# A change to a kernel

A Trainium2 kernel in raw Bass. Each change is traced through the code before it is run; then its result is given, and at the end why.

## The inputs

From the reference program:

~~~python
D_MODEL = 1024
BATCH = 1
SEQ = 256
DEPTH = 2
N_META = 16
N_EVEN = (DEPTH + 1) // 2
N_ODD = DEPTH // 2
EPS = 1e-6
CONV_CH = D_MODEL // 2
CONV_WIDTH = 31
SB_HEADS = 8
SB_HEAD_DIM = 64
SB_WIDTH = SB_HEADS * SB_HEAD_DIM
Q_BLOCK = 128
EVEN_IN = 2 * CONV_CH + 3 * SB_WIDTH
EVEN_MIX = CONV_CH + SB_WIDTH
LRU_WIDTH = 1408
LRU_BLOCKS = 16
LRU_BLOCK_DIM = LRU_WIDTH // LRU_BLOCKS
LRU_CONV_WIDTH = 4
LRU_C = 8.0
D_FF = 2688
N_EXPERTS = 8
TOP_K = 2
D_FF_EXPERT = 3584
kernel_name = 'hybrid_conv_stickbreak_rglru_moe'
_drawn_inputs = setup_inputs
def setup_inputs(seed: int = 0) -> dict:
    key = jax.random.key(seed)
    ks = list(jax.random.split(key, 40))
    D = D_MODEL
    PE, PO = N_EVEN, N_ODD
    def nrm(k, shape, scale):
        return scale * jax.random.normal(k, shape, jnp.float32)
    def gain(k, shape):
        return 1.0 + 0.05 * jax.random.normal(k, shape, jnp.float32)
    u = jax.random.uniform(ks[26], (PO, LRU_WIDTH), jnp.float32, 0.9, 0.999)
    p = u ** (1.0 / LRU_C)
    lru_lambda = jnp.log(p) - jnp.log1p(-p)
    return {
        'x': nrm(ks[0], (BATCH, SEQ, D), 1.0),
        'meta_tokens': nrm(ks[1], (N_META, D), 1.0),
        'mix_norm_even': gain(ks[2], (PE, D)),
        'w_in_even': nrm(ks[3], (PE, D, EVEN_IN), D ** -0.5),
        'conv_w': nrm(ks[4], (PE, CONV_WIDTH, CONV_CH), CONV_WIDTH ** -0.5),
        'conv_b': nrm(ks[5], (PE, CONV_CH), 0.01),
        'conv_ln_g': gain(ks[6], (PE, CONV_CH)),
        'conv_ln_b': nrm(ks[7], (PE, CONV_CH), 0.01),
        'q_norm_g': gain(ks[8], (PE, SB_HEAD_DIM)),
        'k_norm_g': gain(ks[9], (PE, SB_HEAD_DIM)),
        'w_out_even': nrm(ks[10], (PE, EVEN_MIX, D), EVEN_MIX ** -0.5),
        'ffn_norm_even': gain(ks[11], (PE, D)),
        'ffn_w_gate': nrm(ks[12], (PE, D, D_FF), D ** -0.5),
        'ffn_w_up': nrm(ks[13], (PE, D, D_FF), D ** -0.5),
        'ffn_w_down': nrm(ks[14], (PE, D_FF, D), D_FF ** -0.5),
        'mix_norm_odd': gain(ks[15], (PO, D)),
        'w_in_odd': nrm(ks[16], (PO, D, 2 * LRU_WIDTH), D ** -0.5),
        'lru_conv_w': nrm(ks[17], (PO, LRU_CONV_WIDTH, LRU_WIDTH), LRU_CONV_WIDTH ** -0.5),
        'lru_conv_b': nrm(ks[18], (PO, LRU_WIDTH), 0.01),
        'gate_r_w': nrm(ks[19], (PO, LRU_BLOCKS, LRU_BLOCK_DIM, LRU_BLOCK_DIM), LRU_BLOCK_DIM ** -0.5),
        'gate_r_b': nrm(ks[20], (PO, LRU_WIDTH), 0.01),
        'gate_i_w': nrm(ks[21], (PO, LRU_BLOCKS, LRU_BLOCK_DIM, LRU_BLOCK_DIM), LRU_BLOCK_DIM ** -0.5),
        'gate_i_b': nrm(ks[22], (PO, LRU_WIDTH), 0.01),
        'lru_lambda': lru_lambda,
        'w_out_odd': nrm(ks[23], (PO, LRU_WIDTH, D), LRU_WIDTH ** -0.5),
        'ffn_norm_odd': gain(ks[24], (PO, D)),
        'router_w': nrm(ks[25], (PO, D, N_EXPERTS), D ** -0.5),
        'moe_w_gate': nrm(ks[27], (PO, N_EXPERTS, D, D_FF_EXPERT), D ** -0.5),
        'moe_w_up': nrm(ks[28], (PO, N_EXPERTS, D, D_FF_EXPERT), D ** -0.5),
        'moe_w_down': nrm(ks[29], (PO, N_EXPERTS, D_FF_EXPERT, D), D_FF_EXPERT ** -0.5),
    }
def setup_inputs(seed=0):
    import zlib
    import numpy as np
    out = dict(_drawn_inputs(seed))
    spreads = {}
    factors = {'conv_ln_b': 3.759, 'q_norm_g': 2.806, 'gate_r_b': 31.391, 'gate_i_b': 8.0}
    for name, (base, spread) in spreads.items():
        noise = np.random.default_rng([zlib.crc32(name.encode()), seed]).standard_normal(out[name].shape)
        drawn = base * np.exp(spread * noise) if base else spread * noise
        out[name] = __import__('jax').numpy.asarray(drawn.astype(out[name].dtype))
    for name, factor in factors.items():
        out[name] = (out[name] * factor).astype(out[name].dtype)
    return out
~~~

## The kernel

This version passes the check below. Parts that the changes do not touch are left out, as marked.

~~~python
import numpy as np
import concourse.bass as bass
from concourse import mybir
from contextlib import ExitStack
F32 = mybir.dt.float32
F32R = mybir.dt.float32r
I32 = mybir.dt.int32
ALU = mybir.AluOpType
ACT = mybir.ActivationFunctionType
AX = mybir.AxisListType
D = 1024
SEQ = 256
META = 16
T = SEQ + META
KD = D // 128
EPS = 1e-6
# ... lines 17 to 25 left out
KL = LRU // 128
# ... lines 27 to 37 left out
for _name, _n in (("mix_norm_even", KD), ("ffn_norm_even", KD), ("mix_norm_odd", KD), ("conv_w", CONV_W * CT),
                  ("conv_b", CT), ("ln_g", CT), ("ln_b", CT), ("q_g", 1), ("k_g", 1), ("lru_conv_w", LRU_CONV * KL),
                  ("lru_conv_b", KL), ("r_b", KL), ("i_b", KL), ("lam", KL), ("router", KD * NE)):
# ... lines 41 to 84 left out
BAND_UNITS = [[m for m in (2 * j, 2 * j + 1) if m < KL] for j in range((KL + 1) // 2)]
BAND_TILES = [(m, g, i) for ms in BAND_UNITS for m in ms for g in range(2) for i in band_inputs(m)]
def unit_table():
# ... lines 88 to 109 left out
    for ms in BAND_UNITS:
        n = sum(2 * len(band_inputs(m)) for m in ms)
# ... lines 112 to 121 left out
U_FFN2 = U_FFN1 + 2 * ((KF + 1) // 2)
U_IN_O = U_FFN2 + 12
U_BAND = U_IN_O + (KL + 1) // 2
U_GELU = U_BAND + len(BAND_UNITS)
U_OUT_O = U_GELU + (KL + 1) // 2
U_MOE = U_OUT_O + (KL + 1) // 2
assert U_MOE == len(UNITS)
CONV_PE = CT - 1
CONV_EARLY, CONV_PER_UNIT, CONV_PER_PAIR = 8, 10, 6
CONV_ORDER = [(s, c) for s in range(12) for c in range(2)]
CONV_ORDER += [x for s in range(12) for x in ((2 * s, 2), (12 + s, 0), (2 * s + 1, 2), (12 + s, 1))]
CONV_ORDER += [(s, c) for s in range(24, CONV_W) for c in range(CONV_PE)]
assert sorted(CONV_ORDER) == [(s, c) for s in range(CONV_W) for c in range(CONV_PE)]
PAD = CONV_W - 1
RAW = 7
MOE_RAW = 14
HI = 6
WIDTH = 2048
PER_ITEM = 3 * sum(WIDTHS) * D // (128 * WIDTH)
assert PER_ITEM % MOE_RAW == 0 and PER_ITEM % HI == 0
MAX_EXTRA = 4
ITEMS = NE + MAX_EXTRA + 1
LAG = 5
# ... lines 145 to 154 stand in the diff
    return sum(2 * n_units(x) for x in range(s)) + sum(n_units(x) for x in range(s - 1))
def u_unit(s):
    return g_unit(s) + n_units(s)
def d_unit(s):
    return g_unit(s + 1) + 2 * n_units(s + 1) if s < STEPS - 1 else PER_ITEM - n_units(s)
def nth(i, n, c):
    if isinstance(i, tuple):
        return i[0] * (2 * n) + (n * i[1] + c)
    return n * i + c
def of_large(b, n, c):
    return b[0] * n + (n * b[1] + c)
def after_item(i, d):
    return (i[0], i[1] + d) if isinstance(i, tuple) else i + d
def trunk_kernel(nc, a, out):
    base = [(nc.sbuf_base + 63) // 64 * 64]
    ctx = ExitStack()
    def sb(name, shape, dt=F32):
        n = 4
        for s in shape[1:]:
            n *= s
        t = nc.alloc_sbuf_tensor_at(name, shape, dt, offset=base[0])
        base[0] += (n + 31) // 32 * 32
        return t
    with ctx:
        raw = [sb(f"raw{i}", [128, WIDTH]) for i in range(RAW)]
        base[0] -= RAW * 4 * WIDTH
        raw_lo = [sb(f"raw_lo{i}", [128, WIDTH], F32R) for i in range(RAW)]
        whi = [sb(f"whi{i}", [128, WIDTH], F32R) for i in range(HI)]
# ... lines 183 to 189 stand in the diff
        sp_t = sb("sp_t", [128, 4, KL])
        lam_end = base[0]
        router_g = sb("router_g", [128, KD, NE])
        top = base[0]
        h = sb("h", [128, KD, T])
        hn_top = base[0]
        hn_hi = sb("hn_hi", [128, KD, T], F32R)
        hn_lo = sb("hn_lo", [128, KD, T], F32R)
        scr = sb("scr", [128, KD, T])
        rs = sb("rs", [128, 2, T])
        phase = base[0]
        mix_hi = sb("mix_hi", [128, KD, T], F32R)
        mix_lo = sb("mix_lo", [128, KD, T], F32R)
        qf = sb("qf", [128, CT, T])
        kf = sb("kf", [128, CT, T])
        vf = sb("vf", [128, 3, 512])
        uin = sb("uin", [128, CT, T])
        cacc = sb("cacc", [128, CT, T])
        sg = sb("sg", [128, 2, T])
        upad_hi = sb("upad_hi", [128, PAD + T], F32R)
        upad_lo = sb("upad_lo", [128, PAD + T], F32R)
        tap_hi = sb("tap_hi", [128, CONV_W], F32R)
        tap_lo = sb("tap_lo", [128, CONV_W])
        zm = sb("zm", [128, 2, 2, NS])
        lx = sb("lx", [128, 2, 2, NS])
        ll = sb("ll", [128, 2, 2, NS])
        ww = sb("ww", [128, 2, 2, NS])
        e_end = base[0]
        base[0] = phase
        hid_hi = sb("hid_hi", [128, KF, T], F32R)
        hid_lo = sb("hid_lo", [128, KF, T], F32R)
        fsg = sb("fsg", [128, 2, T])
        fh = sb("fh", [128, 2, T])
        fgs = sb("fgs", [128, 2, T])
        gain_k = sb("gain_k", [128, KD])
        f_end = base[0]
        base[0] = phase
        xb_hi = sb("xb_hi", [128, KL, T], F32R)
        xb_lo = sb("xb_lo", [128, KL, T], F32R)
        over_xb = base[0]
        xc = sb("xc", [128, KL, T])
        base[0] -= 4 * KL * T
        gg = sb("gg", [128, KL, SEQ])
        base[0] += 4 * KL * (T - SEQ)
        rg = sb("rg", [128, KL, T])
        ig = sb("ig", [128, KL, T])
        xn = sb("xn", [128, 2, T])
        tt = sb("tt", [128, KL, T])
        o_end = base[0]
        tt_end = hn_top + 4 * KL * T
        base[0] = hn_top + 2 * 4 * KD * T
        h_tok = sb("h_tok", [128, 2, D])
        base[0] = top + 4 * KD * T
        acc = sb("acc", [128, 2, D])
        sel_m = sb("sel_m", [128, 2, CHUNK])
        sel_t = sb("sel_t", [128, 2 * CHUNK])
        cmpa = sb("cmpa", [128, 2 * NE, NE])
        cmpb = sb("cmpb", [128, 2 * NE, NE])
        assert base[0] <= tt_end
        base[0] = tt_end
        gain = sb("gain", [128, D])
        assert base[0] <= hn_top + 2 * 4 * KD * T
        xs = sb("xs", [128, 2, D])
        xe_hi = sb("xe_hi", [128, KD, CHUNK], F32R)
        xe_lo = sb("xe_lo", [128, KD, CHUNK], F32R)
        base[0] -= 2 * 4 * KD * CHUNK
        xe_f = sb("xe_f", [128, KD, SMALL])
        base[0] += 2 * 4 * KD * CHUNK - 4 * KD * SMALL
        turn_top = base[0]
        ht_hi = sb("ht_hi", [128, 1024], F32R)
        ht_lo = sb("ht_lo", [128, 1024], F32R)
        base[0] -= 2 * 4 * 1024
        ht_f = sb("ht_f", [128, 512])
# ... lines 263 to 270 left out
        gates = sb("gates", [128, 2, NE])
# ... lines 272 to 289 left out
        sq = sb("sq", [128, D])
        base[0] = top
        silu = sb("silu", [128, 1024])
        hb = sb("hb", [128, 1024])
        assert base[0] <= hn_top
        base[0] = nc.sbuf_usable_end // 32 * 32 - 7 * 4 * WIDTH
        assert m_end <= base[0] and over_xb <= base[0] + 4 * WIDTH, (m_end, over_xb, base[0])
        over_xb_raw = sb("over_xb_raw", [128, WIDTH])
        over_gates_raw = [sb(f"over_gates_raw{i}", [128, WIDTH]) for i in range(6)]
        base[0] -= 7 * 4 * WIDTH
        over_xb_lo = sb("over_xb_lo", [128, WIDTH], F32R)
        over_gates_lo = [sb(f"over_gates_lo{i}", [128, WIDTH], F32R) for i in range(6)]
        moe_raw = over_gates_raw + [raw[(U_MOE + j) % RAW] for j in range(RAW)] + [over_xb_raw]
        moe_raw_lo = over_gates_lo + [raw_lo[(U_MOE + j) % RAW] for j in range(RAW)] + [over_xb_lo]
        assert max(e_end, f_end, o_end) <= nc.sbuf_usable_end, (top, e_end, f_end, o_end, m_end)
        P = ctx.enter_context(nc.psum_tensor("P", [128, 8, 512], F32))
        def cst(name):
            o, n = CON[name]
            return con[:, o:o + n]
        def v(name, i=0, n=1):
            o = VEC[name][0] + i
            return vec[:, o:o + n]
        def sem(name):
            return ctx.enter_context(nc.semaphore(name))
# ... lines 314 to 320 stand in the diff
        turned_h, h_tok_ready = sem("turned_h"), sem("h_tok_ready")
        hi_ready = sem("hi_ready")
        lo_ready = sem("lo_ready")
        unit_used = sem("unit_used")
        sq_ready, ss_ready, root_ready, nf_ready, nhi_ready, norm_ready = (
            sem(n) for n in ("sq_ready", "ss_ready", "root_ready", "nf_ready", "nhi_ready", "norm_ready"))
        dve_step = sem("dve_step")
        act_step = sem("act_step")
        sig_ready = sem("sig_ready")
        uin_ready = sem("uin_ready")
        conv_step = sem("conv_step")
        pad_set, tap_hi_ready, tap_lo_ready, upad_hi_ready, upad_lo_ready, conv_copied = (
            sem(n) for n in ("pad_set", "tap_hi_ready", "tap_lo_ready", "upad_hi_ready", "upad_lo_ready", "conv_copied"))
        qk_copied = sem("qk_copied")
        qk_squared = sem("qk_squared")
        v_copied = sem("v_copied")
        qk_ss, qk_root, qk_normed = (sem(n) for n in ("qk_ss", "qk_root", "qk_normed"))
        z_done, zm_ready, ln_ready, l_ready, r_done, wz_ready, wexp_ready, w_ready, pv_done = (
            sem(n) for n in ("z_done", "zm_ready", "ln_ready", "l_ready", "r_done", "wz_ready", "wexp_ready",
                             "w_ready", "pv_done"))
        attn_hi, attn_lo = sem("attn_hi"), sem("attn_lo")
        mean_done, xc_ready, xsq_ready, var_done, var_root, ln_scaled, ln_silu, ln_hi, ln_lo = (
            sem(n) for n in ("mean_done", "xc_ready", "xsq_ready", "var_done", "var_root", "ln_scaled",
                             "ln_silu", "ln_hi", "ln_lo"))
        added_e = sem("added_e")
        ffn_silu, ffn_h, ffn_hi, ffn_lo, added_f = (sem(n) for n in ("ffn_silu", "ffn_h", "ffn_hi", "ffn_lo", "added_f"))
        ffn_scaled, ffn_up, xn_ready, gelu_scaled = (
            sem(n) for n in ("ffn_scaled", "ffn_up", "xn_ready", "gelu_scaled"))
# ... lines 349 to 356 stand in the diff
        out_half, xt_done, xt_act, xt_dve, logits_done, lmax_ready, lexp_ready, chosen_ready, slots_done, counted, pos_ready, head_ready = (
            sem(n) for n in ("out_half", "xt_done", "xt_act", "xt_dve", "logits_done", "lmax_ready", "lexp_ready",
                             "chosen_ready", "slots_done", "counted", "pos_ready", "head_ready"))
        gathered_half, xe_hi_half, xe_half = sem("gathered_half"), sem("xe_hi_half"), sem("xe_half")
        sel_ready, gathered, xe_hi_ready, xe_ready = (sem(n) for n in ("sel_ready", "gathered", "xe_hi_ready", "xe_ready"))
        selt_done, selt_ready = sem("selt_done"), sem("selt_ready")
        silu_ready, h_ready, turned, ht_hi_ready, ht_ready = (
            sem(n) for n in ("silu_ready", "h_ready", "turned", "ht_hi_ready", "ht_ready"))
        ys_ready, scattered, acc_added = (sem(n) for n in ("ys_ready", "scattered", "acc_added"))
        stored = sem("stored")
        def km(ap):
            return ap.rearrange("(k p) m -> p k m", p=128)
        view = {"w_in_even": km(a["w_in_even"][0]), "w_v": km(a["w_in_even"][0])[:, :, 2 * CONV_CH + 1024:EVEN_IN],
                "w_out_even": km(a["w_out_even"][0]), "ffn_w_gate": km(a["ffn_w_gate"][0]),
                "ffn_w_up": km(a["ffn_w_up"][0]), "ffn_w_down": km(a["ffn_w_down"][0]),
                "w_in_odd": km(a["w_in_odd"][0]), "w_out_odd": km(a["w_out_odd"][0])}
        def unit_source(u):
            name, at, k, w = UNITS[u]
            if name == "band":
                return a["band"][:, at * 128:(at + k) * 128].rearrange("p (k m) -> p k m", m=128)
            if name in ("w_v", "w_out_odd"):
                return view[name][:, at:at + k, :]
            if name == "ffn_w_down":
                return view[name][:, at[1]:at[1] + k, at[0]:at[0] + w]
# ... lines 381 to 391 left out
        def band_bank(j):
            return 4 * (j % 2)
# ... lines 394 to 401 left out
        def afters(u):
            return [d for d in range(u - AHEAD, u - 1) if d >= 0 and u == d + (2 if d < U_BAND else AHEAD)]
# ... lines 404 to 424 left out
        def _(sp):
# ... lines 426 to 429 left out
            for u in range(U_MOE):
                if u == 2:
                    sp.dma_start(con[:, :], a["con"]).then_inc(con_in, 16)
                if u >= RAW:
                    sp.wait_ge(unit_used, u - RAW + 1)
# ... lines 435 to 441 left out
            sp.wait_ge(unit_used, U_OUT_O)
# ... lines 443 to 447 left out
            def load_expert(i, e, first=False):
                def load(k, src, kk):
                    if first and k < 6:
                        sp.wait_ge(y_lo_ready, KL)
                    elif first and k < MOE_RAW - 1:
                        sp.wait_ge(unit_used, U_MOE + (k - 6) - RAW + 1)
                    elif first and k == MOE_RAW - 1:
                        sp.wait_ge(unit_used, U_MOE)
                    else:
                        sp.wait_ge(unit_used, nth(i, PER_ITEM, U_MOE + k - MOE_RAW + 1))
# ... lines 458 to 463 left out
                        for q in range(n_units(s)):
                            load(g_unit(s) + q, w_gate[e, :, kk * q:kk * q + kk, f], kk)
                        for q in range(n_units(s)):
                            load(u_unit(s) + q, w_up[e, :, kk * q:kk * q + kk, f], kk)
                    if s >= 1:
                        for q in range(n_units(s - 1)):
                            load(d_unit(s - 1) + q, w_down[s - 1][e, q], 2)
            def expert_of(n):
                return sp.value_load(head_i[0:1, bass.ds(n, 1)], min_val=0, max_val=NE - 1)
            load_expert(0, 0, first=True)
            sp.wait_ge(head_ready, 1)
            with sp.Fori(0, (NE - 2) // 2) as p:
                load_expert((p, 1), expert_of(p * 2 + 1))
                load_expert((p, 2), expert_of(p * 2 + 2))
            load_expert(NE - 1, expert_of(NE - 1))
            sp.wait_ge(head_ready, 2)
            extra = sp.value_load(head_i[0:1, 0:1], min_val=0, max_val=MAX_EXTRA)
            with sp.If(extra > 0):
                with sp.Fori(0, extra) as j:
                    load_expert(j + NE, expert_of(j + NE))
            sp.wait_ge(acc_added, 4 * extra + 4 * NE)
            sp.dma_start(out[0].rearrange("(c p) d -> p c d", p=128), acc[:, :, :]).then_inc(stored, 16)
            sp.wait_ge(stored, 16)
# ... lines 487 to 493 stand in the diff
                pool.tensor_tensor(ww[:, p % 2], ww[:, p % 2], both(cst("mask")), ALU.mult).then_inc(w_ready, 1)
            for j, ms in enumerate(BAND_UNITS):
                m0, n = ms[0], len(ms)
                pool.wait_ge(xb_ready, TAPS * KL)
                pool.wait_ge(gates_ready, j + 1)
                pool.tensor_tensor(ig[:, m0:m0 + n], ig[:, m0:m0 + n], xc[:, m0:m0 + n], ALU.mult).then_inc(xi_ready, 1)
        @block.scalar
        def _(act):
            steps = [0]
            def step(ins):
                steps[0] += 1
                ins.then_inc(act_step, 1)
                act.wait_ge(act_step, steps[0])
            def split_hi(u):
                if u >= HI:
                    act.wait_ge(unit_used, u - HI + 1)
                if UNITS[u][0] == "diag":
                    diagonals(u)
                    return
                act.wait_ge(raw_full[u % RAW], 16 * loads(u))
                w = unit_width(u)
                act.activation(whi[u % HI][:, 0:w], raw[u % RAW][:, 0:w], ACT.Copy).then_inc(hi_ready, 1)
            def diagonals(u):
# ... lines 517 to 519 left out
                for j in range(n):
                    last = act.activation(whi[u % HI][:, w * j:w * j + w], cst("ident"), ACT.Copy,
                                          scale=tap_hi[:, at + j:at + j + 1].bitcast(F32))
                last.then_inc(hi_ready, 1)
            def inverse_root(dst, total, n, ready):
                step(act.activation(dst, total, ACT.Ln, scale=1.0 / n, bias=eps[:, 0:1]))
                act.activation(dst, dst, ACT.Exp, scale=-0.5).then_inc(ready, 1)
            def square_pair(n, c):
                if n > 0:
                    act.wait_ge(added_e if n == 1 else added_f, c + 1)
                    for k in (2 * c, 2 * c + 1):
                        last = act.activation(hn_hi[:, k], h[:, k], ACT.Copy, scale=v(NORMS[n], k))
# ... lines 532 to 542 left out
            def after(u):
                if u in (1, 3):
                    act.wait_ge(unit_used, u + 1)
                    if u == 3:
                        act.wait_ge(uin_ready, 1)
                    act.activation(sg[:, :, :], P[:, pair(u):pair(u) + 2, 0:T], ACT.Sigmoid).then_inc(sig_ready, 1)
                    if u == 3:
                        act.preload_act_table_set("natural_log_exp_and_others")
                elif U_Q <= u < U_DIAG:
                    if u < U_V:
                        dst, c = (qf if u < U_K else kf), 2 * ((u - U_Q) % 2)
                        act.wait_ge(unit_used, u + 1)
# ... lines 555 to 558 left out
                    if u == U_V + 1:
                        act.wait_ge(unit_used, u + 1)
# ... lines 561 to 575 left out
                elif U_OUT_E <= u < U_FFN1:
                    if u == U_OUT_E:
                        act.preload_act_table_set("natural_log_exp_and_others")
# ... lines 579 to 589 left out
                    act.activation(hid_hi[:, 2 * j:2 * j + n], fh[:, 0:n], ACT.Copy).then_inc(ffn_hi, 1)
                elif U_FFN2 <= u < U_IN_O and (u - U_FFN2) % 3 == 2:
                    if u == U_FFN2 + 2:
                        act.preload_act_table_set("natural_log_exp_and_others")
                        step(act.activation(sp_t[:, 0], v("lam", 0, KL), ACT.Abs))
                        act.activation(sp_t[:, 0], sp_t[:, 0], ACT.Exp, scale=-1.0).then_inc(lam_exp, 1)
                    square_pair(2, (u - U_FFN2) // 3)
                    if u == U_IN_O - 1:
                        late_root(2)
                elif U_IN_O <= u < U_BAND:
                    j = u - U_IN_O
                    if j >= 1:
                        xb_high(j - 1)
                    act.wait_ge(xn_ready, j + 1)
                    for t in range(min(2, KL - 2 * j)):
                        m = 2 * j + t
                        last = act.activation(xc[:, m], xn[:, t], ACT.Identity,
                                              scale=v("lru_conv_w", TAPS * KL + m), bias=v("lru_conv_b", m))
                    last.then_inc(conv_begun, 1)
                    if j in (1, 3):
                        c = j // 2
                        act.wait_ge(turned_h, c + 1)
                        act.activation(h_tok[:, c].rearrange("p (b n) -> p b n", b=2), P[:, 6:8, :], ACT.Copy)\
# ... lines 613 to 624 stand in the diff
                        last = act.activation(tt[:, m], rg[:, m], ACT.Tanh, scale=c4[:, m:m + 1])
                    last.then_inc(tanh_ready, 1)
                    if j == len(BAND_UNITS) - 1:
# ... lines 628 to 641 stand in the diff
                    act.wait_ge(zm_ready, p + 1)
                    if p >= 2:
                        act.wait_ge(l_ready, p - 1)
                    step(act.activation(lx[:, b], zm[:, b], ACT.Abs))
                    step(act.activation(lx[:, b], lx[:, b], ACT.Exp, scale=-1.0))
                    act.activation(lx[:, b], lx[:, b], ACT.Ln, bias=1.0).then_inc(ln_ready, 1)
                def high(p):
                    act.wait_ge(pv_done, p + 1)
                    act.activation(mix_hi[:, CT + p], P[:, 6, 0:T], ACT.Copy).then_inc(attn_hi, 1)
                log_part(0)
                log_part(1)
                for p in range(HEADS // 2):
                    if p == 0:
                        split_hi(U_OUT_E)
                    elif p == 1:
                        act.wait_ge(unit_used, U_OUT_E)
                        act.activation(cacc[:, CONV_PE], P[:, 7, 0:T], ACT.Identity, bias=v("conv_b", CONV_PE))\
                            .then_inc(conv_copied, 1)
                    elif p == 2:
                        split_hi(U_OUT_E + 1)
                    else:
                        for c in range(CT):
                            act.wait_ge(xc_ready, c + 1)
                            act.activation(scr[:, c], cacc[:, c], ACT.Square).then_inc(xsq_ready, 1)
                    act.wait_ge(wz_ready, p + 1)
                    if p >= 2:
                        act.wait_ge(pv_done, p - 1)
                    act.activation(ww[:, p % 2], zm[:, p % 2], ACT.Exp).then_inc(wexp_ready, 1)
                    if p + 2 < HEADS // 2:
                        log_part(p + 2)
                    if p >= 1:
                        high(p - 1)
                act.wait_ge(var_done, 1)
                inverse_root(rs[:, 0], P[:, 1, 0:T], CONV_CH, var_root)
                for c in range(CT):
                    act.wait_ge(ln_scaled, c + 1)
                    act.activation(uin[:, c], cacc[:, c], ACT.Silu, scale=v("ln_g", c), bias=v("ln_b", c))\
                        .then_inc(ln_silu, 1)
# ... lines 680 to 696 stand in the diff
            act.preload_act_table_set("natural_log_exp_and_others")
            act.wait_ge(ones_set, 2)
            for c in range(4):
                if c % 2 == 0:
                    act.wait_ge(h_in[c // 2], 16)
                square_pair(0, c)
            split_hi(0)
            norm_high(0)
            for u in range(U_MOE):
                if u >= 1 and u not in (U_OUT_E, U_OUT_E + 1):
# ... lines 707 to 712 stand in the diff
                return nth(i, 16 * (PER_ITEM // MOE_RAW), 16 * (k // MOE_RAW + 1))
            def split_item_hi(i, k, after_small=False):
                u = U_MOE + k
                act.wait_ge(moe_full[k % MOE_RAW], landed(i, k))
                if k < HI and after_small:
                    act.wait_ge(unit_used, nth(i, PER_ITEM, u - HI + 1 - PER_ITEM))
                else:
                    act.wait_ge(unit_used, nth(i, PER_ITEM, u - HI + 1))
                act.activation(whi[u % HI][:, :], moe_raw[k % MOE_RAW][:, :], ACT.Copy).then_inc(hi_ready, 1)
            for k in range(4):
                split_item_hi(0, k)
            def turned_copy(c, half):
                k = slice(4 * half, 4 * half + 4) if half is not None else slice(0, KD)
                return xnt[:, k, 128 * c:128 * c + 128], P[:, 2 * c:2 * c + 2, :].rearrange("p b (k t) -> p (b k) t", t=128)[:, k]
            act.preload_act_table_set("sqrt_and_others")
            def squares(c):
                act.wait_ge(h2_ready, c + 1)
                act.activation(sq[:, :], acc[:, c], ACT.Square, accum_out=st[:, c:c + 1]).then_inc(h2_sq, 1)
                act.wait_ge(h2_sq, c + 1)
            squares(0)
            act.wait_ge(xt_done, 2)
            act.activation(*turned_copy(0, None), ACT.Copy).then_inc(xt_act, 1)
            squares(1)
# ... lines 736 to 738 left out
            act.activation(st[:, 6:8], st[:, 4:6], ACT.Sqrt).then_inc(h2_root, 1)
# ... lines 740 to 742 left out
            for c in range(2):
                act.activation(ex[:, c], lg[:, c], ACT.Exp, scale=st[:, 6 + c:7 + c], bias=st[:, 8 + c:9 + c])\
# ... lines 745 to 758 left out
            def finish(i, was_small):
                act.wait_ge(unit_used, nth(i, PER_ITEM, U_MOE + PER_ITEM))
# ... lines 761 to 764 left out
            def used(i, k):
                act.wait_ge(unit_used, nth(i, PER_ITEM, U_MOE + k + 1))
# ... lines 767 to 826 left out
        def _(dve):
# ... lines 828 to 844 left out
            def inverse(dst, src, n, ready, at):
                dve.tensor_scalar(dst, src, 1.0 / n, EPS, ALU.mult, ALU.add).then_inc(ready, 1)
# ... lines 847 to 881 left out
            def after(u):
# ... lines 883 to 904 left out
                elif U_OUT_E <= u < U_FFN1:
                    m = 2 * (u - U_OUT_E)
                    dve.wait_ge(unit_used, u + 1)
# ... lines 908 to 913 left out
                elif U_FFN1 <= u < U_FFN2 and (u - U_FFN1) % 2 == 1:
                    j = (u - U_FFN1) // 2
                    n = min(2, KF - 2 * j)
                    dve.wait_ge(unit_used, u + 1)
# ... lines 918 to 924 left out
                        .then_inc(ffn_up, 1)
                    dve.wait_ge(ffn_up, j + 1)
                    dve.wait_ge(ffn_silu, j + 1)
                    dve.tensor_tensor(fh[:, 0:n], fsg[:, 0:n], fh[:, 0:n], ALU.mult).then_inc(ffn_h, 1)
                    dve.wait_ge(ffn_h, j + 1)
                    dve.wait_ge(ffn_hi, j + 1)
                    dve.tensor_tensor(hid_lo[:, 2 * j:2 * j + n], fh[:, 0:n],
                                      hid_hi[:, 2 * j:2 * j + n].bitcast(F32), ALU.subtract).then_inc(ffn_lo, 1)
                elif U_FFN2 <= u < U_IN_O and (u - U_FFN2) % 3 == 2:
                    c = (u - U_FFN2) // 3
                    b = down_bank(c)
                    if c == 0:
                        gained_router()
                    dve.wait_ge(unit_used, u + 1)
                    dve.tensor_tensor(h[:, 2 * c:2 * c + 2], P[:, b:b + 2, 0:T], h[:, 2 * c:2 * c + 2], ALU.add)\
                        .then_inc(added_f, 1)
                    if c == 1:
                        decay_rates()
                    if c >= 1:
                        late_low(2, c - 1)
                    if c == 3:
                        late_low(2, 3)
                elif U_IN_O <= u < U_BAND:
# ... lines 948 to 955 stand in the diff
                    for m in SCAN_AT.get(u, ()):
                        scan(m)
                    if 0 <= g < len(BAND_UNITS):
                        for m in BAND_UNITS[g]:
                            gated(m)
            def qk_norm(n):
                x, g = (qf, "q_g") if n < 2 else (kf, "k_g")
                dve.wait_ge(qk_root, n + 1)
                for c in range(2):
                    j = 2 * (n % 2) + c
                    dve.scalar_tensor_tensor(out=x[:, j], in0=x[:, j], scalar=v(g), in1=rs[:, c],
                                             op0=ALU.mult, op1=ALU.mult).then_inc(qk_normed, 1)
            def attention():
                dve.wait_ge(con_in, 16)
                def masked(p):
                    dve.wait_ge(z_done, p + 1)
                    if p >= 2:
                        dve.wait_ge(wexp_ready, p - 1)
                    z = 2 * (p % 2)
                    for hd in range(2):
                        ins = dve.scalar_tensor_tensor(out=zm[:, p % 2, hd], in0=P[:, z + hd, 0:NS],
                                                       scalar=HD ** -0.5, in1=cst("mask"), op0=ALU.mult, op1=ALU.mult)
                    ins.then_inc(zm_ready, 1)
# ... lines 979 to 1031 left out
            def decay_rates():
# ... lines 1033 to 1050 left out
                dve.tensor_scalar(c8n[:, :], c4[:, :], -2.0, None, ALU.mult).then_inc(lam_ready, 1)
            def lru_conv(u):
                j = u - U_IN_O
                n = min(2, KL - 2 * j)
                dve.wait_ge(unit_used, u + 1)
                dve.wait_ge(root_ready, 3)
                if j >= 1:
                    dve.wait_ge(xb_ready, 2 * TAPS * j)
                    dve.wait_ge(conv_begun, j)
# ... lines 1060 to 1064 left out
                dve.wait_ge(conv_begun, j + 1)
# ... lines 1066 to 1078 left out
            def scan(m):
                dve.wait_ge(xi_ready, m // 2 + 1)
                dve.wait_ge(decay_ready, m + 1)
                dve.wait_ge(bscale_ready, m // 2 + 1)
                step(dve.scalar_tensor_tensor(out=tt[:, m], in0=rg[:, m], scalar=1.0, in1=tt[:, m],
                                              op0=ALU.add, op1=ALU.mult))
                step(dve.tensor_tensor(ig[:, m], ig[:, m], tt[:, m], ALU.mult))
                dve.tensor_tensor_scan(tt[:, m], rg[:, m], ig[:, m], 0.0, ALU.mult, ALU.add).then_inc(scanned, 1)
            def gelu_input(g):
                n = min(2, KL - 2 * g)
                dve.wait_ge(unit_used, U_GELU + g + 1)
                if g == 0:
                    dve.wait_ge(xi_ready, len(BAND_UNITS))
                dve.tensor_tensor(gg[:, 2 * g:2 * g + n], P[:, gelu_bank(g):gelu_bank(g) + n, 0:SEQ],
                                  by_token(n, slice(META, T)), ALU.mult).then_inc(gelu_scaled, 1)
            def gated(m):
                dve.wait_ge(scanned, m + 1)
                dve.wait_ge(gelu_ready, m // 2 + 1)
                dve.tensor_tensor(tt[:, m, META:T], tt[:, m, META:T], gg[:, m], ALU.mult).then_inc(y_ready, 1)
            def y_low(m):
                dve.wait_ge(y_hi_ready, m + 1)
                dve.tensor_tensor(xb_lo[:, m, 0:SEQ], tt[:, m, META:T], xb_hi[:, m, 0:SEQ].bitcast(F32),
                                  ALU.subtract).then_inc(y_lo_ready, 1)
            dve.memset(upad_hi[:, 0:PAD].bitcast(F32), 0.0).then_inc(pad_set, 1)
            dve.memset(upad_lo[:, 0:PAD].bitcast(F32), 0.0).then_inc(pad_set, 1)
            dve.wait_ge(params_in, 16)
# ... lines 1105 to 1110 stand in the diff
                    xb_low(len(BAND_UNITS) - 1)
                for d in afters(u):
                    after(d)
            def split_item_lo(b, k):
                u = U_MOE + k
                dve.wait_ge(hi_ready, of_large(b, PER_ITEM, u + 1))
                dve.tensor_tensor(moe_lo(k), moe_raw[k % MOE_RAW][:, :], whi[u % HI][:, :].bitcast(F32),
                                  ALU.subtract).then_inc(lo_ready, 1)
            for k in range(READY_LO - 2):
                split_item_lo((0, 0), k)
            dve.wait_ge(h_tok_ready, 2)
            for c in range(2):
                if c == 0:
                    dve.wait_ge(out_half, 1)
                else:
                    dve.wait_ge(unit_used, U_MOE)
                dve.tensor_tensor(acc[:, c].rearrange("p (b n) -> p b n", b=2), P[:, 4 + 2 * c:6 + 2 * c, :],
                                  h_tok[:, c].rearrange("p (b n) -> p b n", b=2), ALU.add).then_inc(h2_ready, 1)
            dve.wait_ge(xt_done, 4)
            dve.tensor_copy(xnt[:, 4:8, 128:256], P[:, 3, :].rearrange("p (k t) -> p k t", k=4)).then_inc(xt_dve, 1)
            tie = cst("tie").rearrange("p (e j) -> p e j", e=NE)
            def choose(c):
                a, b = cmpa[:, NE * c:NE * c + NE], cmpb[:, NE * c:NE * c + NE]
                dve.wait_ge(logits_done, c + 1)
# ... lines 1135 to 1170 left out
            def gate_table():
# ... lines 1172 to 1175 left out
                for c in range(2):
                    last = dve.tensor_scalar(gates[:, c], ex[:, c], st[:, 14 + c:15 + c], None, ALU.mult)
                step(last)
                step(dve.tensor_copy(item_gate[:, :, 0:1], gates[:, :, 0:1]))
# ... lines 1180 to 1194 left out
            def order_items():
                take = cmpa[:, NE:2 * NE - 1]
                for src, dst in ((pos, item_pos), (gates, item_gate)):
# ... lines 1198 to 1215 left out
            def further_chunk(j):
                for src, dst in ((pos, item_pos), (gates, item_gate)):
# ... lines 1218 to 1263 left out
            def large(i, b, first, next_small, after_small, whole=False):
                if after_small:
                    xe_low(b)
                for k in range(PER_ITEM):
# ... lines 1268 to 1282 left out
                    for s in range(STEPS):
                        if s >= 1 and done == u_unit(s) - 1:
                            turn_low(b, s - 1)
                        if done == u_unit(s) + n_units(s) - 1:
                            dve.wait_ge(unit_used, nth(i, PER_ITEM, U_MOE + done + 1))
# ... lines 1288 to 1298 left out
            def small(i, before, whole):
                turn_low(before, STEPS - 1)
                finish_add(after_item(i, -1))
                for s in range(STEPS):
                    n = WIDTHS[s] // 2
                    dve.wait_ge(unit_used, nth(i, PER_ITEM, U_MOE + u_unit(s) + n_units(s)))
# ... lines 1305 to 1323 left out
        def _(pe):
            def three(dst, w_hi, w_lo, x_hi, x_lo, start, stop, weights_move=False):
                for n, (w, x) in enumerate(((w_hi, x_hi), (w_hi, x_lo), (w_lo, x_hi))):
# ... lines 1327 to 1329 left out
            def features(u, x_hi, x_lo, bank, k0=0, start=True, stop=True, cols=slice(0, T), norm=None, sums=None):
# ... lines 1331 to 1343 left out
                last.then_inc(unit_used, 1)
# ... lines 1345 to 1359 left out
            pe.wait_ge(ones_set, 2)
# ... lines 1361 to 1373 left out
            for u in (U_V, U_V + 1):
# ... lines 1375 to 1382 left out
                last.then_inc(unit_used, 1)
# ... lines 1384 to 1397 left out
            def taps(u):
# ... lines 1399 to 1408 left out
                last.then_inc(unit_used, 1)
# ... lines 1410 to 1497 left out
            for u in range(U_IN_O, U_BAND):
# ... lines 1499 to 1509 left out
            for u in range(U_BAND, U_GELU):
                j = u - U_BAND
# ... lines 1512 to 1515 left out
                else:
                    pe.wait_ge(gates_ready, j - 1)
                pe.wait_ge(xb_lo_ready, min(j + 2, len(BAND_UNITS)))
                pe.wait_ge(lo_ready, u + 1)
                at = 0
                for n, m in enumerate(BAND_UNITS[j]):
                    for g in range(2):
                        near = band_inputs(m)
                        for x in near:
                            last = three(P[:, band_bank(j) + 2 * n + g, 0:T], whi[u % HI][:, at:at + 128],
# ... lines 1526 to 1528 left out
                last.then_inc(unit_used, 1)
            for u in range(U_GELU, U_OUT_O):
                n = u - U_GELU
                if n < 3:
                    pe.wait_ge(gates_ready, len(BAND_UNITS) - (1 if n < 2 else 0))
# ... lines 1534 to 1537 left out
            for u in range(U_OUT_O, U_MOE):
                pe.wait_ge(lo_ready, u + 1)
                for kk in range(UNITS[u][2]):
                    m = 2 * (u - U_OUT_O) + kk
# ... lines 1542 to 1550 left out
                last.then_inc(unit_used, 1)
# ... lines 1552 to 1606 left out
            def large_in(b, unit, s, bank, first=False):
                kk_n = KD // n_units(s)
                for q in range(n_units(s)):
# ... lines 1610 to 1618 left out
                    last.then_inc(unit_used, 1)
# ... lines 1620 to 1629 left out
            def large_down(i, b, s):
                pe.wait_ge(ht_ready, nth(i, STEPS, s + 1))
                for q in range(n_units(s)):
# ... lines 1633 to 1641 left out
                    last.then_inc(unit_used, 1)
# ... lines 1643 to 1670 left out
            def small_in(i, unit, s, dst):
                kk_n = KD // n_units(s)
                half = WIDTHS[s] // 2
                for q in range(n_units(s)):
# ... lines 1675 to 1680 left out
                    last.then_inc(unit_used, 1)
# ... lines 1682 to 1691 left out
            def small_down(i, s):
                pe.wait_ge(ht_ready, nth(i, STEPS, s + 1))
                tiles = WIDTHS[s] // 128
                for q in range(n_units(s)):
# ... lines 1696 to 1703 left out
                    last.then_inc(unit_used, 1)
# ... lines 1705 to 1739 left out
def kernel(**inputs):
# ... lines 1741 to 1759 left out
    put("r_b", _tiles(x["gate_r_b"][0]))
    put("i_b", _tiles(x["gate_i_b"][0]))
# ... lines 1762 to 1771 left out
    for n, (m, g, i) in enumerate(BAND_TILES):
# ... lines 1773 to 1785 left out
~~~

## The check

Each version is built for the chip and then run in the instruction-level simulator with its race detector on. The run must end, and the outputs must be finite and agree with the reference within bounds. A version can fail by a data race, a semaphore race, a deadlock, NaN or inf, wrong values, a read of memory that it has not written, or a refusal by the build. The simulator fills memory that was never written with NaN and refuses most reads of bytes that still belong to an earlier tile. The race detector takes semaphore waits and drains, with what follows from them, as order. Queue order serves between TensorE's matmuls and transposes, except in the row-tile case below; on another engine it does not order a compute instruction's write after an earlier compute instruction's read, whatever the distance. It also counts as data races, when nothing orders them, two engines on one PSUM bank and 32-partition quadrant, reads included; two matmuls from different row tiles of one tiling mode into one bank and quadrant; and two Pool instructions in which different Q7 cores both read or both write the same 16 partitions, the cores being counted from each operand's start partition. A wait on an engine's compute instruction covers its earlier compute instructions. Most reads of SBUF or PSUM bytes last written under another tensor's name are refused, padding included.

## Change 1, to the kernel above

~~~diff
--- before.py
+++ after.py
@@ -145,10 +145,11 @@
 NORMS = ("mix_norm_even", "ffn_norm_even", "mix_norm_odd")
 READY, READY_LO = 6, 4
 FINISH_AT = 2
-SCAN_AT = {U_BAND + 5: (0, 1, 2), U_GELU: (3, 4), U_GELU + 1: (5, 6), U_GELU + 2: (7, 8), U_GELU + 3: (9, 10)}
+SCAN_AT = {U_BAND + 5: (0, 1, 2), U_GELU: (3, 4), U_GELU + 1: (5, 6), U_GELU + 2: (7, 8), U_GELU + 3: (9,),
+           U_GELU + 4: (10,)}
 TAPS = LRU_CONV - 1
 assert [m for ms in SCAN_AT.values() for m in ms] == list(range(KL))
-AHEAD = 4
+AHEAD, GATES_AHEAD = 4, 3
 def n_units(s):
     return WIDTHS[s] * D // (128 * WIDTH)
 def g_unit(s):
@@ -183,7 +184,7 @@
         con = sb("con", [128, NCON])
         vec = sb("vec", [128, NVEC])
         ones = sb("ones", [128, 128])
-        eps = sb("eps", [128, 1])
+        eps = sb("eps", [128, 2])
         lam_top = base[0]
         c4 = sb("c4", [128, KL])
         c8n = sb("c8n", [128, KL])
@@ -314,7 +315,7 @@
         params_in = sem("params_in")
         h_in = [sem(f"h_in{c}") for c in range(2)]
         con_in = sem("con_in")
-        ones_set = sem("ones_set")
+        ones_set, tiny_set = sem("ones_set"), sem("tiny_set")
         gain_in, gain_k_in, router_ready = sem("gain_in"), sem("gain_k_in"), sem("router_ready")
         raw_full = [sem(f"raw_full{i}") for i in range(RAW)]
         moe_full = [sem(f"moe_full{i}") for i in range(MOE_RAW)]
@@ -349,8 +350,8 @@
         xb_ready, xb_hi_ready, xb_lo_ready, gelu_ready, gates_ready = (
             sem(n) for n in ("xb_ready", "xb_hi_ready", "xb_lo_ready", "gelu_ready", "gates_ready"))
         lam_exp, lam_ready = sem("lam_exp"), sem("lam_ready")
-        conv_begun, tanh_ready, decay_ready, bscale_ready, xi_ready = (
-            sem(n) for n in ("conv_begun", "tanh_ready", "decay_ready", "bscale_ready", "xi_ready"))
+        conv_begun, tanh_ready, tt_log, decay_ready, bscale_ready, xi_ready = (
+            sem(n) for n in ("conv_begun", "tanh_ready", "tt_log", "decay_ready", "bscale_ready", "xi_ready"))
         scanned, y_ready, y_hi_ready, y_lo_ready = sem("scanned"), sem("y_ready"), sem("y_hi_ready"), sem("y_lo_ready")
         h2_ready, h2_sq, h2_inv, h2_root, xs_ready = (
             sem(n) for n in ("h2_ready", "h2_sq", "h2_inv", "h2_root", "xs_ready"))
@@ -487,7 +488,8 @@
         @block.gpsimd
         def _(pool):
             pool.memset(ones[:, :], 1.0).then_inc(ones_set, 1)
-            pool.memset(eps[:, :], EPS).then_inc(ones_set, 1)
+            pool.memset(eps[:, 0:1], EPS).then_inc(ones_set, 1)
+            pool.memset(eps[:, 1:2], 1e-37).then_inc(tiny_set, 1)
             pool.wait_ge(con_in, 16)
             for p in range(HEADS // 2):
                 pool.wait_ge(wexp_ready, p + 1)
@@ -613,12 +615,6 @@
                             .then_inc(h_tok_ready, 1)
                 elif U_BAND <= u < U_GELU:
                     j = u - U_BAND
-                    act.wait_ge(unit_used, u + 1)
-                    for n, m in enumerate(BAND_UNITS[j]):
-                        b = band_bank(j) + 2 * n
-                        act.activation(rg[:, m], P[:, b, 0:T], ACT.Sigmoid, bias=v("r_b", m))
-                        last = act.activation(ig[:, m], P[:, b + 1, 0:T], ACT.Sigmoid, bias=v("i_b", m))
-                    last.then_inc(gates_ready, 1)
                     act.wait_ge(lam_ready, 1)
                     act.wait_ge(gates_ready, j + 1)
                     for m in BAND_UNITS[j]:
@@ -628,14 +624,14 @@
                         decays()
                 elif U_GELU <= u <= U_OUT_O:
                     g = u - U_GELU
+                    if g >= 1:
+                        for m in BAND_UNITS[g - 1]:
+                            y_high(m)
                     if u < U_OUT_O:
                         n = min(2, KL - 2 * g)
                         act.wait_ge(gelu_scaled, g + 1)
                         act.activation(gg[:, 2 * g:2 * g + n], gg[:, 2 * g:2 * g + n], ACT.Gelu_apprx_tanh)\
                             .then_inc(gelu_ready, 1)
-                    if g >= 1:
-                        for m in BAND_UNITS[g - 1]:
-                            y_high(m)
             def attention():
                 def log_part(p):
                     b = p % 2
@@ -680,17 +676,28 @@
                     act.wait_ge(ln_silu, c + 1)
                     act.activation(mix_hi[:, c], uin[:, c], ACT.Copy).then_inc(ln_hi, 1)
                 high(HEADS // 2 - 1)
+            def gates(j):
+                act.wait_ge(unit_used, U_BAND + j + 1)
+                for n, m in enumerate(BAND_UNITS[j]):
+                    b = band_bank(j) + 2 * n
+                    act.activation(rg[:, m], P[:, b, 0:T], ACT.Sigmoid, bias=v("r_b", m))
+                    last = act.activation(ig[:, m], P[:, b + 1, 0:T], ACT.Sigmoid, bias=v("i_b", m))
+                last.then_inc(gates_ready, 1)
             def xb_high(j):
                 n = min(2, KL - 2 * j)
                 act.wait_ge(xb_ready, TAPS * (2 * j + n))
                 act.activation(xb_hi[:, 2 * j:2 * j + n], xc[:, 2 * j:2 * j + n], ACT.Copy).then_inc(xb_hi_ready, 1)
             def decays():
                 act.wait_ge(tanh_ready, len(BAND_UNITS))
-                for m in range(KL):
-                    act.activation(rg[:, m], rg[:, m], ACT.Exp, scale=c8n[:, m:m + 1]).then_inc(decay_ready, 1)
-                for ms in BAND_UNITS:
-                    act.activation(tt[:, ms[0]:ms[0] + len(ms)], tt[:, ms[0]:ms[0] + len(ms)], ACT.Sqrt)\
-                        .then_inc(bscale_ready, 1)
+                act.wait_ge(tiny_set, 1)
+                act.preload_act_table_set("natural_log_exp_and_others")
+                for j, ms in enumerate(BAND_UNITS):
+                    two = tt[:, ms[0]:ms[0] + len(ms)]
+                    act.activation(two, two, ACT.Ln, bias=eps[:, 1:2]).then_inc(tt_log, 1)
+                    for m in ms:
+                        act.activation(rg[:, m], rg[:, m], ACT.Exp, scale=c8n[:, m:m + 1]).then_inc(decay_ready, 1)
+                    act.wait_ge(tt_log, j + 1)
+                    act.activation(two, two, ACT.Exp, scale=0.5).then_inc(bscale_ready, 1)
             def y_high(m):
                 act.wait_ge(y_ready, m + 1)
                 act.activation(xb_hi[:, m, 0:SEQ], tt[:, m, META:T], ACT.Copy).then_inc(y_hi_ready, 1)
@@ -707,6 +714,9 @@
                     split_hi(u)
                 if u == U_BAND + 2:
                     xb_high(len(BAND_UNITS) - 1)
+                    act.preload_act_table_set("sigmoid_and_others")
+                if U_BAND <= u - GATES_AHEAD < U_GELU:
+                    gates(u - GATES_AHEAD - U_BAND)
                 for d in afters(u):
                     after(d)
             def landed(i, k):
@@ -948,8 +958,6 @@
                     lru_conv(u)
                 else:
                     g = u - U_GELU
-                    if 0 <= g < len(BAND_UNITS):
-                        gelu_input(g)
                     if 1 <= g <= len(BAND_UNITS):
                         for m in BAND_UNITS[g - 1]:
                             y_low(m)
@@ -1105,6 +1113,8 @@
             split_lo(0)
             norm_low(0)
             for u in range(U_MOE):
+                if U_GELU <= u - AHEAD < U_OUT_O:
+                    gelu_input(u - AHEAD - U_GELU)
                 if u >= 1 and u not in (U_OUT_E, U_OUT_E + 1):
                     split_lo(u)
                 if u == U_BAND + 2:
~~~

### Trace

1. The diff in order:
   - `SCAN_AT` moves scan 10 from `U_GELU + 3` to `U_GELU + 4`. `GATES_AHEAD = 3` is new.
   - `eps` grows to [128, 2].
   - Semaphores `tiny_set` and `tt_log` are added.
   - Pool fills `eps[:, 0:1]` and `eps[:, 1:2]` separately.
   - The ACT sigmoids (PSUM `band_bank(j)` into `rg`, `ig`, `gates_ready`) leave `after`.
   - ACT `y_high` moves in front of the Gelu of the same `after`.
   - `gates(j)` is a new function. `decays` takes Ln then Exp on `tt` in place of Sqrt, interleaved with the decay Exps.
   - The ACT main loop gains a sigmoid preload and the `gates` call.
   - DVE `gelu_input` moves from `after` to the top of the loop body, before `split_lo(u)`.

2. Constants. `SCAN_AT` and the band banks name 11 tiles, so `KL` = 11. The band units are (0,1), (2,3), (4,5), (6,7), (8,9), (10). Hence `U_GELU = U_BAND + 6`, `U_OUT_O = U_GELU + 6`, `U_MOE = U_OUT_O + 6`. The flattened `SCAN_AT` is 0..10, so its assert holds. `afters(u)` gives d = u-4 for d at or above `U_BAND`, and d = u-2 below it.

3. `eps`. Its old size of 4 bytes rounds to 32, and its new size of 8 also rounds to 32, so no address moves. `inverse_root` reads `eps[:, 0:1]` after `act.wait_ge(ones_set, 2)`. That count still comes from the `ones` memset and the first `eps` memset. Can the two small Pool memsets conflict? They write different columns, and each core keeps its own 16 partitions in both, so no. Column 1 is read by the Ln after `act.wait_ge(tiny_set, 1)`. Each of the two small memsets writes its bytes under the name `eps`. The semaphores, with two more, number under the 256 on the core, of which some are reserved.

4. Gates timing. `gates(j)` runs at u = `U_BAND`+j+3: j=0 at `U_BAND+3`, j=3 at `U_GELU`, j=5 at `U_GELU+2`. `after(U_BAND+j)` runs at `U_BAND`+j+4, one pass later and after `gates(j+1)`. Its `act.wait_ge(gates_ready, j + 1)` thus meets an increment already issued, even for j=5 at `U_GELU+3`, where no further gates call exists. Tanh therefore reads an `rg` that has landed. The count may already be j+2, but one in-order engine makes every increment, so j+1 can only mean units 0..j.

5. Is there a cycle between gates and PE? `gates(j)` waits `unit_used >= U_BAND+j+1`. PE's band unit j waits `gates_ready >= j-1`, that is gates(0..j-2), issued earlier by ACT. It also waits for splits up to `U_BAND`+j. For j=4 it waits `xb_lo_ready` 6, which needs `xb_high(5)`. That is issued at `U_BAND+2`, before any gates call. `split_hi(U_BAND+j+3)` waits `unit_used >= U_BAND+j-2`, which is earlier still. No cycle. PE gelu units 0 and 1 wait `gates_ready` 5, and unit 2 waits 6. ACT issues gates(5) after `split_hi(U_GELU+2)` with only unit `U_BAND+5` required, so that closes too.

6. PSUM collision for the moved reads. Band unit j uses banks 4*(j%2) upward. While gates(1) reads banks 4 to 7, PE may run unit 2 in banks 0 to 3, and only after `gates_ready` 1. Unit 3 returns to banks 4 to 7 only at `gates_ready` 2. `rg` and `ig` have memory from an earlier phase. The first write follows `unit_used >= U_BAND+1`, which lies behind all FFN and input units in PE order, so their operands are free. The FFN helper tiles were consumed by ACT and DVE before the lo split that fed unit `U_BAND`.

7. Pool waits `gates_ready` j+1 and `xb_ready` before `ig *= xc`. Earlier gates only satisfy this wait earlier. ACT does not touch `ig` again after gates(j).

8. `decays` at ACT u=`U_GELU+3`. `tanh_ready` reaches 6 on its own earlier instructions, so every Tanh has finished both reading `rg` and writing `tt`. Ln for j=0 rewrites `tt[0:2]` and the two Exps rewrite `rg[0]`, `rg[1]`. `act.wait_ge(tt_log, 1)` then orders Ln before Exp with scale 0.5. In a middle trip, j=3, the wait is 4. In the last, j=5, tile 10 alone is used and the wait is 6. Can DVE touch `tt` between Ln and Exp? `scan(m)` waits `bscale_ready >= m//2+1`, incremented by that second Exp, and `decay_ready >= m+1`. Decay increments still come in order 0..10. Closed.

9. Values. exp(0.5·ln(x + 1e-37)) is sqrt(x). x = tanh(c4·r), where `u` in 0.9..0.999 and a sigmoid away from 0 give positive numbers around 1e-4 to 1e-1. Ln is near -9 at the smallest, so fp32 error in half of it is about 1e-6 relative or smaller. 1e-37 is a normal fp32 and guards a zero. The Trainium skill, in its page ScalarE: Activation LUTs, puts sigmoid with tanh in one set, and exp with ln in `natural_log_exp_and_others`. It also says the compiler puts a load before each activation that needs one, and that Copy belongs to every set. Gelu after `decays` therefore gets its own load, and the splits keep working.

10. `gelu_input(g)` runs at DVE u=`U_GELU`+g+4, before `split_lo(u)`. Could it need that split? It waits `unit_used >= U_GELU+g+1`. PE unit g needs only `lo_ready` up to `U_GELU`+g+1, four splits earlier. PE's extra waits for n >= 3 are in lines left out. They were served when the same call came later in the same trip, and earlier `gelu_input` calls remain earlier. For g=0 `xi_ready` 6 needs gates(5), issued by ACT at `U_GELU+2`. g=5 falls at u=`U_OUT_O+3`, below `U_MOE`, so no call is lost.

11. `gg` lies over `xc`. Are all `xc` readers done at `gelu_input(0)`? Pool: `xi_ready` 6. ACT `xb_high`: it precedes gates(5), which Pool waited for. DVE `xb_low`: its `xb_lo_ready` was awaited by PE band units, and `unit_used >= U_GELU+1` brings that back to DVE. Later g follow the same waits. Closed.

12. ACT order in `after(U_GELU+g)`. At g=1, `y_high(0)` waits `y_ready` 1. DVE does gated(0), gated(1) in its `after(U_GELU)`, needing `gelu_ready` 1, given by ACT at g=0. So `y_high` before Gelu(1) needs nothing from Gelu(1). DVE between these trips runs `gelu_input(1)` and `split_lo(U_GELU+5)`. That split needs `split_hi(U_GELU+5)`, which ACT issues before `after`. At g=5, `y_high(8)` and `y_high(9)` need gated(8,9) from DVE's `after(U_GELU+4)`, with `gelu_ready` 5 given. At g=6, only `y_high(10)` remains. No cycle.

13. Scans. `U_BAND+5` is handled by DVE at u=`U_GELU+3`, the trip in which ACT performs `decays` after its own split. Scan 9 comes at `U_GELU+3`, scan 10 at `U_GELU+4`, where gated(8,9) needs only `scanned` 10. gated(10) comes at `U_GELU+5`, with `scanned` 11 available.

14. WAR on `xb_hi` and `xb_lo`. `y_high(0)` rewrites what band units read. ACT had waited `unit_used >= U_BAND+6` in gates(5), and DVE's `xb_low` reads precede those units by `xb_lo_ready`. `y_low` comes after `unit_used >= U_GELU+1`. The MoE loads over `rg`, `ig`, `gg` and `tt` wait `y_lo_ready` 11. That follows the last `y_high`, hence the last Gelu and all ACT work of `decays`, and DVE's scans.

15. Weighing: no fault was found. The riskiest new access is the in-place Exp over `tt` straight after the Ln, closed by `act.wait_ge(tt_log, j + 1)`. Next is the early `gg` write over `xc`, closed by `dve.wait_ge(xi_ready, len(BAND_UNITS))`. What remains open is the unseen PE waits around the gelu banks, whose order with `gelu_scaled` is not weakened. The forecast is a pass.

Verdict before the run: it passes the check (chance of passing: 90 in 100).

### Result

The version passed the check.

## Why change 1 passed

A near version failed with a data race:

~~~text
RaceCondition: Single-core race (core 0)
WRITE(ll_96) without proper synchronization with prior op WRITE(tiny_111) which is Pool instruction #7, but this WRITE is only synchronized with Pool instructions through #6.
Prior Instruction I-1500 :  PL Memset out=[dt.float32@tiny_111_set:[[1, 128], [1, 1]]] mode=Const constant=34086122  update:S[tiny_set]++1
[cut]
~~~

From that version to this one:

~~~diff
--- before.py
+++ after.py
@@ -185,5 +185,5 @@
         vec = sb("vec", [128, NVEC])
         ones = sb("ones", [128, 128])
-        eps = sb("eps", [128, 1])
+        eps = sb("eps", [128, 2])
         lam_top = base[0]
         c4 = sb("c4", [128, KL])
@@ -236,5 +236,4 @@
         ig = sb("ig", [128, KL, T])
         xn = sb("xn", [128, 2, T])
-        tiny = sb("tiny", [128, 1])
         tt = sb("tt", [128, KL, T])
         o_end = base[0]
@@ -490,6 +489,6 @@
         def _(pool):
             pool.memset(ones[:, :], 1.0).then_inc(ones_set, 1)
-            pool.memset(eps[:, :], EPS).then_inc(ones_set, 1)
-            pool.memset(tiny[:, :], 1e-37).then_inc(tiny_set, 1)
+            pool.memset(eps[:, 0:1], EPS).then_inc(ones_set, 1)
+            pool.memset(eps[:, 1:2], 1e-37).then_inc(tiny_set, 1)
             pool.wait_ge(con_in, 16)
             for p in range(HEADS // 2):
@@ -695,5 +694,5 @@
                 for j, ms in enumerate(BAND_UNITS):
                     two = tt[:, ms[0]:ms[0] + len(ms)]
-                    act.activation(two, two, ACT.Ln, bias=tiny[:, 0:1]).then_inc(tt_log, 1)
+                    act.activation(two, two, ACT.Ln, bias=eps[:, 1:2]).then_inc(tt_log, 1)
                     for m in ms:
                         act.activation(rg[:, m], rg[:, m], ACT.Exp, scale=c8n[:, m:m + 1]).then_inc(decay_ready, 1)
~~~

The easiest place to break was the home of the 1e-37 constant. Pool writes it at kernel start, and ACT reads it only in `decays`, so its bytes must survive every phase up to there.

The near version allocated `tiny` between `xn` and `tt`, in the odd-block layout that starts at `base[0] = phase`. The even-block buffers, `ll` among them, start from that same `phase`. The message names the pair: WRITE(ll_96) against the `tiny` memset, Pool instruction #7, with the `ll` writer synchronized only through #6. A wait on the earlier `ones_set` increments does not cover the later memset. The engine that writes `ll` is not printed, though it is likely Vector. Ordering the two writes alone would not save the constant, because the later `ll` write would replace it (not run).

Here `eps = sb("eps", [128, 2])` stands before `lam_top` and `top`, below every printed phase reset, so no phase buffer covers column 1. `act.wait_ge(tiny_set, 1)` orders the memset before the Ln that reads `eps[:, 1:2]`.

The deciding rule comes from the message and the stated check: two writes of the same bytes, other than by TensorE's matmuls and transposes, need a wait or an explicit drain that covers the earlier one. The allocation code shows that both layouts start at `phase`; that `tiny` falls inside `ll` comes from the message, since the value of `NS` is not printed.

On a chip. No chip run of this version is shown, and a pass in the simulator leaves that open.

The trace in hindsight. The forecast was right. 

Step 3 came closest to the deciding place: it found that `eps` stays within 32 bytes and that `tiny_set` guards the read. It never asked whether a phase buffer could overwrite those bytes, which is the near version's fault. Step 15 ranked the `tt` and `gg` accesses highest instead.

Step 9 weighs rounding in the Ln but leaves out the Exp table's own error, up to 165 ULP measured over [1,2) by the Trainium skill. The pass shows the values stay within bounds. Step 10 leans on left-out PE waits for n >= 3, and step 6 on unseen FFN reads. The pass settles both for the simulator.

To carry over. When a constant written once at kernel start is added to a kernel whose phases share SBUF addresses, check that no buffer written before its last read covers its bytes, and that its reader is ordered after its own memset by semaphore waits or drains, with what follows from them, such as a wait on the semaphore of that memset or of a later compute instruction of that engine.
